# A change to a kernel

A Trainium2 kernel in raw Bass. Each change is traced through the code before it is run; then its result is given, and at the end why.

## The inputs

From the reference program:

~~~python
D_MODEL = 2048
BATCH = 1
SEQ = 256
DEPTH = 1
RET_HEADS = 8
RET_DK = 128
RET_DV = 256
RET_CHUNK = 128
ROPE_BASE = 10000.0
SWA_Q_HEADS = 16
SWA_KV_HEADS = 4
SWA_HEAD_DIM = 64
SWA_WINDOW = 128
SWA_BLOCK = 128
D_FF = 5632
CONV_WIDTH = 3
RMS_EPS = 1e-6
RET_QK_W = RET_HEADS * RET_DK
RET_V_W = RET_HEADS * RET_DV
SWA_Q_W = SWA_Q_HEADS * SWA_HEAD_DIM
SWA_KV_W = SWA_KV_HEADS * SWA_HEAD_DIM
IN_WIDTHS = (RET_QK_W, RET_QK_W, RET_V_W, RET_V_W, SWA_Q_W, SWA_KV_W, SWA_KV_W, D_MODEL, D_MODEL)
IN_WIDTH = sum(IN_WIDTHS)
IN_SPLITS = tuple(int(s) for s in np.cumsum(IN_WIDTHS)[:-1])
kernel_name = "hybrid_retention_swa_sink_convffn"
_drawn_inputs = setup_inputs
def setup_inputs(seed: int = 0) -> dict:
    key = jax.random.key(seed)
    ks = jax.random.split(key, 16)
    f = jnp.float32
    L = DEPTH
    def nrm(k, shape, scale):
        return jax.random.normal(k, shape, f) * scale
    return {
        "x": jax.random.normal(ks[0], (BATCH, SEQ, D_MODEL), f),
        "g_pre_mix": 1.0 + nrm(ks[1], (L, D_MODEL), 0.02),
        "w_in": nrm(ks[2], (L, D_MODEL, IN_WIDTH), D_MODEL ** -0.5),
        "w_ret_o": nrm(ks[3], (L, RET_V_W, D_MODEL), RET_V_W ** -0.5),
        "w_swa_o": nrm(ks[4], (L, SWA_Q_W, D_MODEL), SWA_Q_W ** -0.5),
        "w_out": nrm(ks[5], (L, D_MODEL, D_MODEL), D_MODEL ** -0.5),
        "swa_sinks": nrm(ks[6], (L, SWA_Q_HEADS), 0.5),
        "g_post_mix": 1.0 + nrm(ks[7], (L, D_MODEL), 0.02),
        "g_pre_ffn": 1.0 + nrm(ks[8], (L, D_MODEL), 0.02),
        "w_up": nrm(ks[9], (L, D_MODEL, 2 * D_FF), D_MODEL ** -0.5),
        "conv_w": nrm(ks[10], (L, CONV_WIDTH, 2 * D_FF), CONV_WIDTH ** -0.5),
        "conv_b": nrm(ks[11], (L, 2 * D_FF), 0.01),
        "w_down": nrm(ks[12], (L, D_FF, D_MODEL), D_FF ** -0.5),
        "g_post_ffn": 1.0 + nrm(ks[13], (L, D_MODEL), 0.02),
    }
def setup_inputs(seed=0):
    import zlib
    import numpy as np
    out = dict(_drawn_inputs(seed))
    spreads = {}
    factors = {'swa_sinks': 5.094,
     'g_post_mix': 3.433,
     'g_pre_ffn': 3.452,
     'conv_b': 6.883,
     'g_post_ffn': 4.806}
    for name, (base, spread) in spreads.items():
        noise = np.random.default_rng([zlib.crc32(name.encode()), seed]).standard_normal(out[name].shape)
        drawn = base * np.exp(spread * noise) if base else spread * noise
        out[name] = __import__('jax').numpy.asarray(drawn.astype(out[name].dtype))
    for name, factor in factors.items():
        out[name] = (out[name] * factor).astype(out[name].dtype)
    return out
~~~

## The kernel

This version passes the check below. Parts that the changes do not touch are left out, as marked.

~~~python
from contextlib import ExitStack
import numpy as np
import concourse.bass as bass
from concourse import mybir
ALU = mybir.AluOpType
ACT = mybir.ActivationFunctionType
AX = mybir.AxisListType
F32 = mybir.dt.float32
F32R = mybir.dt.float32r
I32 = mybir.dt.int32
P = 128
D_MODEL = 2048
SEQ = 256
TT = SEQ // P
KT = D_MODEL // P
RET_HEADS, RET_DK, RET_DV = 8, 128, 256
SWA_HEADS, SWA_KV, SWA_DH, WINDOW = 16, 4, 64, 128
D_FF = 5632
EPS = 1e-6
NB = 512
CHUNK = 2048
HALF = CHUNK // 2
RAW_SLOTS = 4
# ... lines 24 to 26 left out
RQ_AT = SV_AT + SWA_KV * SWA_DH
RK_AT = RQ_AT + RET_HEADS * RET_DK
RV_AT = RK_AT + RET_HEADS * RET_DK
SQ_AT = RV_AT + RET_HEADS * RET_DV
RG_AT = SQ_AT + SWA_HEADS * SWA_DH
GR_AT = RG_AT + RET_HEADS * RET_DV
GS_AT = GR_AT + D_MODEL
PROJ_W = GS_AT + D_MODEL
PROJ_BLOCKS = PROJ_W // NB
G_MERGE = PROJ_BLOCKS
# ... lines 37 to 39 left out
G_DOWN = G_UP + UP_GROUPS
DOWN_GROUPS = D_FF // (4 * P)
GROUPS = G_DOWN + DOWN_GROUPS
# ... lines 43 to 51 stand in the diff
def fill_bank(f):
    return 4 + f % 4
def build(nc, weights, x, g_pre, g_ffn, g_post_mix, g_post_ffn, sinks, conv, ident, decay, rope, band, out):
    with ExitStack() as ctx:
        base = (nc.sbuf_base + 31) // 32 * 32
        def place(name, shape, dt, at):
            return nc.alloc_sbuf_tensor_at(name, shape, dt, offset=base + at)
        def sem(name):
            return ctx.enter_context(nc.semaphore(name))
        RAW_AT = 0
        HI_AT = RAW_AT + RAW_SLOTS * CHUNK * 4
        LO_AT = HI_AT + HALF_SLOTS * HALF * 4
        XT_AT = LO_AT + HALF_SLOTS * HALF * 4
        NAT0_AT = XT_AT + KT * 2 * SEQ * 4
        NAT1_AT = NAT0_AT + PROJ_W * 4
        X_AT = NAT1_AT + PROJ_W * 4
        SMALL_AT = X_AT + TT * D_MODEL * 4
        raw = place("raw", [P, RAW_SLOTS, CHUNK], F32, RAW_AT)
        w_hi = place("w_hi", [P, HALF_SLOTS, HALF], F32R, HI_AT)
        w_lo = place("w_lo", [P, HALF_SLOTS, HALF], F32R, LO_AT)
        xt = place("xt", [P, KT, 2, SEQ], F32R, XT_AT)
        nat = place("nat", [P, TT, PROJ_W], F32, NAT0_AT)
        x_in = place("x_in", [P, TT, D_MODEL], F32, X_AT)
# ... lines 75 to 77 left out
        swa_qk = place("swa_qk", [P, 2, TT, P], F32, X_AT + 12288)
        swa_qk_t = place("swa_qk_t", [P, 2, SEQ], F32, X_AT + 14336)
# ... lines 80 to 86 left out
        gate_t = place("gate_t", [P, 2, TT, NB], F32, NAT0_AT + RQ_AT * 4)
        swa_xt = place("swa_xt", [P, 8, 2, SEQ], F32R, X_AT)
# ... lines 89 to 100 left out
        def tile(name, shape):
            at, size = small[0], 4 * int(np.prod(shape[1:]))
# ... lines 103 to 109 left out
        x_ss = tile("x_ss", [P, TT])
        x_rms = tile("x_rms", [P, TT])
        ret_ss = tile("ret_ss", [P, RET_HEADS, TT])
        ret_rms = tile("ret_rms", [P, RET_HEADS, TT])
# ... lines 114 to 125 left out
        x2_rms = tile("x2_rms", [P, TT])
        down_ss = tile("down_ss", [P, TT, 4])
        rs_v = tile("rs_v", [P, RET_HEADS * TT])
# ... lines 129 to 135 stand in the diff
        gain_mix_landed = sem("gain_mix_landed")
        gain_ffn_landed = sem("gain_ffn_landed")
        raw_landed = [sem(f"raw_landed{i}") for i in range(RAW_SLOTS)]
        hi_ready = sem("hi_ready")
        lo_ready = sem("lo_ready")
        weights_used = sem("weights_used")
        fill_done = sem("fill_done")
# ... lines 143 to 148 stand in the diff
        qk_rotated = sem("qk_rotated")
        swa_staged = sem("swa_staged")
        ret_t_done = sem("ret_t_done")
# ... lines 152 to 157 left out
        swa_t_copied = sem("swa_t_copied")
# ... lines 159 to 162 left out
        swa_pt_copied = sem("swa_pt_copied")
        swa_av_done = sem("swa_av_done")
        swa_out = sem("swa_out")
# ... lines 166 to 172 stand in the diff
        x2_ready = sem("x2_ready")
        x2_squared = sem("x2_squared")
        diag_ready = sem("diag_ready")
# ... lines 176 to 186 left out
        def pair(f):
            return ps[:, fill_bank(f), :].rearrange("p (q t) -> p q t", q=2)
        def mix_view(kt, n, part):
            at = (kt % 8) * 2 * SEQ
# ... lines 191 to 215 stand in the diff
                    sp.dma_start(raw[:, j, :], wv[bass.ds(g, 1), j].rearrange("a p n -> p (a n)"))\
                      .then_inc(raw_landed[j], 16)
            ov = out.rearrange("(t p) n -> p t n", p=P)
            for t in range(TT):
                for c in range(2):
                    cols = slice(c * 1024, (c + 1) * 1024)
                    sp.wait_ge(result, 2 * t + c + 1)
                    sp.dma_start(ov[:, t, cols], y_out[:, t, cols]).then_inc(stored, 16)
            sp.wait_ge(stored, 16 * 2 * TT)
        @block.gpsimd
        def _(pool):
# ... lines 227 to 238 stand in the diff
                lo = qk[:, :, :, bass.ds(RET_DK * s, 64)]
                hi = qk[:, :, :, bass.ds(RET_DK * s + 64, 64)]
                for n, (half, table) in enumerate(((lo, 0), (hi, 1), (lo, 1), (hi, 0))):
                    last = pool.tensor_tensor(rot_tmp[:, n], half, rope_sb[:, table], ALU.mult)
                last.then_inc(pool_order, 1)
                pool.wait_ge(pool_order, s + 1)
# ... lines 245 to 253 stand in the diff
            def heads(i, first):
                for u in range(2):
                    s = 2 * i + u
                    if not (first and u == 0):
# ... lines 258 to 266 stand in the diff
            pool.wait_ge(ret_gated, 4)
            pool.dma_start(nat[:, :, RG_AT:GR_AT], x.rearrange("(t p) n -> p t n", p=P))\
                .then_inc(x_again_landed, 16)
            pool.wait_ge(weights_used, H_OUT)
            pool.dma_start(gain_mix[:], g_post_mix).then_inc(gain_mix_landed, 16)
            pool.wait_ge(fill_done, FILL_H2 + 8)
            pool.dma_start(gain_ffn[:], g_post_ffn).then_inc(gain_ffn_landed, 16)
# ... lines 274 to 281 stand in the diff
                                     raw[:, k // 2, (k % 2) * HALF:(k % 2 + 1) * HALF],
                                     ACT.Copy).then_inc(hi_ready, 1)
            def high(f, scale=1.0, gain=None):
                act.wait_ge(fill_done, f + 1)
                if gain is None:
                    nc.scalar.activation(fill_target(f, 0), pair(f), ACT.Copy, scale=scale)\
                        .then_inc(fill_hi, 1)
                    return
                kt = 2 * (f % 8) if f < FILL_H2 else 2 * (f - FILL_H2)
                for q in range(2):
                    last = nc.scalar.activation(fill_target(f, 0)[:, q, :], pair(f)[:, q, :], ACT.Copy,
                                                scale=gain[:, kt + q:kt + q + 1])
                last.then_inc(fill_hi, 1)
            def evict(m, bank):
                act.wait_ge(weights_used, 8 * m + 8)
                for t in range(TT):
                    last = nc.scalar.activation(nat[:, t, bass.ds(NB * m, NB)], ps[:, bank + t, :],
                                                ACT.Copy, scale=x_rms[:, t:t + 1])
                last.then_inc(z_free, 1)
            act.wait_ge(small_landed[1], 16)
# ... lines 302 to 307 stand in the diff
                for u in range(2):
                    for k in range(8):
                        split_hi(2 * i + 1 + u, k)
                        if k == 3:
                            evict(2 * i + u, 2 * u)
            with act.Fori(0, 4) as i:
                for u in range(2):
                    s = 2 * i + u
                    for k in range(8):
                        split_hi(2 * i + 11 + u, k)
                        if k == 3:
                            evict(2 * i + 10 + u, 2 * u)
                            act.wait_ge(ret_t_done, s + 1)
# ... lines 321 to 328 stand in the diff
                                for t, cols in ((0, slice(0, P)), (1, slice(P, 3 * P))):
                                    j = 2 * a + t
                                    nc.scalar.activation(swa_p[:, a, cols], swa_p[:, a, cols], ACT.Exp,
                                                         bias=swa_neg[:, j:j + 1], scale=SWA_DH ** -0.5,
                                                         accum_out=swa_sum[:, j:j + 1])
                            nc.scalar.activation(swa_se[:], swa_sd[:], ACT.Exp).then_inc(swa_exp, 1)
                        if k == 6:
                            act.wait_ge(ret_av_done, s + 1)
                            for t in range(TT):
                                nc.scalar.activation(qk_t[:, t, :], ps[:, 4, t * RET_DV:(t + 1) * RET_DV],
                                                     ACT.Square, accum_out=ret_ss[:, bass.ds(s, 1), t])
                            nc.scalar.activation(nat[:, :, bass.ds(RV_AT + RET_DV * s, RET_DV)],
                                                 ps[:, 4, :].rearrange("p (t v) -> p t v", t=TT),
                                                 ACT.Copy).then_inc(ret_out, 1)
                        if k == 7:
                            act.wait_ge(swa_pt_done, s + 1)
# ... lines 345 to 362 stand in the diff
                    if n == 0:
                        if k == 3:
                            evict(PROJ_BLOCKS - 1, 0)
                            act.wait_ge(weights_used, H_MERGE)
# ... lines 367 to 377 stand in the diff
            def squares(half, done_at, dst, banks, ss, signal):
                act.wait_ge(weights_used, done_at)
                for b, bank in enumerate(banks):
                    nb = 2 * half + b
                    for t in range(TT):
                        nc.scalar.activation(dst(t, nb), ps[:, bank + t, :], ACT.Square,
                                             accum_out=ss[:, t, nb:nb + 1]).then_inc(signal, 1)
            def mixed_out(t, nb):
                return nat[:, t, GS_AT + NB * nb:GS_AT + NB * (nb + 1)]
            for p_ in range(2):
                for k in range(16):
# ... lines 389 to 391 left out
                    if p_ == 1 and k == 3:
                        act.wait_ge(mixed_ready, 4)
# ... lines 394 to 397 left out
            for t in range(TT):
                act.wait_ge(x2_ready, t + 1)
                nc.scalar.activation(nat[:, t, GS_AT:PROJ_W], x2[:, t, :], ACT.Square,
                                     accum_out=x2_ss[:, t:t + 1]).then_inc(x2_squared, 1)
# ... lines 402 to 411 left out
            def up_group_out(i, k, bank):
                if k == 3:
                    act.wait_ge(weights_used, H_UP + 8 * i + 8)
                    nc.scalar.activation(up_lo[:], ps[:, bank:bank + 4, SEQ:2 * SEQ], ACT.Copy)\
                        .then_inc(up_low, 1)
                if k == 4:
# ... lines 418 to 422 left out
                    last.then_inc(tap0, 1)
# ... lines 424 to 458 left out
            for nb in range(4):
                act.wait_ge(weights_used, H_DOWN + 80 + 2 * nb + 2)
                for t in range(TT):
                    nc.scalar.activation(y_out[:, t, nb * NB:(nb + 1) * NB], ps[:, 2 * nb + t, :], ACT.Square,
                                         accum_out=down_ss[:, t, nb:nb + 1]).then_inc(down_squared, 1)
        @block.vector
        def _(dve):
            chain = [0]
            def link(ins):
                ins.then_inc(order, 1)
                chain[0] = chain[0] + 1
                dve.wait_ge(order, chain[0])
            def split_lo(g, k):
                dve.wait_ge(hi_ready, 8 * g + k + 1)
                nc.vector.tensor_tensor(w_lo[:, k % HALF_SLOTS, :],
                                        raw[:, k // 2, (k % 2) * HALF:(k % 2 + 1) * HALF],
                                        w_hi[:, k % HALF_SLOTS, :].bitcast(F32), ALU.subtract)\
                    .then_inc(lo_ready, 1)
            def low(f, scale=1.0, gain=None):
                dve.wait_ge(fill_hi, f + 1)
                hi = fill_target(f, 0).bitcast(F32)
                if gain is None:
                    nc.vector.scalar_tensor_tensor(out=fill_target(f, 1), in0=pair(f), scalar=scale, in1=hi,
                                                   op0=ALU.mult, op1=ALU.subtract).then_inc(fill_lo, 1)
                    return
                kt = 2 * (f % 8) if f < FILL_H2 else 2 * (f - FILL_H2)
                for q in range(2):
                    last = nc.vector.scalar_tensor_tensor(
                        out=fill_target(f, 1)[:, q, :], in0=pair(f)[:, q, :],
                        scalar=gain[:, kt + q:kt + q + 1], in1=hi[:, q, :],
                        op0=ALU.mult, op1=ALU.subtract)
                last.then_inc(fill_lo, 1)
            def rsqrt(y, ss, n, width):
                v, t = rs_v[:, 0:n], rs_t[:, 0:n]
                link(nc.vector.tensor_scalar(v, ss, 1.0 / width, EPS, ALU.mult, ALU.add))
                link(nc.vector.tensor_scalar(y.bitcast(I32), v.bitcast(I32), -0.5, RSQRT_MAGIC,
                                             ALU.mult, ALU.add))
                for _ in range(3):
                    link(nc.vector.tensor_tensor(t, y, y, ALU.mult))
                    link(nc.vector.tensor_tensor(t, t, v, ALU.mult))
                    link(nc.vector.tensor_scalar(t, t, -0.5, 1.5, ALU.mult, ALU.add))
                    link(nc.vector.tensor_tensor(y, y, t, ALU.mult))
            dve.wait_ge(small_landed[1], 16)
# ... lines 502 to 515 stand in the diff
                for k in range(8):
                    split_lo(g, k)
            dve.wait_ge(tables_landed[0], 16)
# ... lines 519 to 521 left out
            start = chain[0]
            with dve.Fori(0, 4) as i:
                for u in range(2):
# ... lines 525 to 555 left out
                    for a in range(2):
                        for t in range(TT):
                            j = 2 * a + t
                            last = nc.vector.tensor_scalar(
                                nat[:, t, bass.ds(SQ_AT + P * s + SWA_DH * a, SWA_DH)],
                                ps[:, 6, SWA_DH * j:SWA_DH * (j + 1)], swa_rden[:, j:j + 1], None, ALU.mult)
                    last.then_inc(swa_out, 1)
            chain[0] = start + 8 * LINKS
            dve.wait_ge(ret_out, RET_HEADS)
# ... lines 565 to 598 stand in the diff
                for k in range(12):
                    split_lo(G_MERGE + (12 * n + k) // 8, (12 * n + k) % 8)
                    if n == 0:
# ... lines 602 to 619 stand in the diff
                    for t in range(TT):
                        dve.wait_ge(out_squared, 4 * half + 2 * b + t + 1)
                        nc.vector.tensor_tensor(nat[:, t, GS_AT + NB * nb:GS_AT + NB * (nb + 1)],
                                                ps[:, bank + t, :], gain_mix[:, NB * nb:NB * (nb + 1)],
                                                ALU.mult).then_inc(out_scaled, 1)
            for p_ in range(2):
                for k in range(16):
# ... lines 627 to 633 stand in the diff
                        dve.wait_ge(gain_mix_landed, 16)
                        scale_out(0, (2, 4))
            for k in range(4):
                split_lo(G_UP, k)
            scale_out(1, (0, 6))
            link(nc.vector.tensor_reduce(tot_ss[:], out_ss[:], AX.X, ALU.add))
# ... lines 640 to 642 left out
            for t in range(TT):
                nc.vector.scalar_tensor_tensor(out=x2[:, t, :], in0=nat[:, t, GS_AT:PROJ_W],
                                               scalar=out_rms[:, t:t + 1], in1=nat[:, t, RG_AT:GR_AT],
                                               op0=ALU.mult, op1=ALU.add).then_inc(x2_ready, 1)
            dve.wait_ge(x2_squared, 2)
            rsqrt(x2_rms[:], x2_ss[:], TT, D_MODEL)
            for t in range(TT):
                last = nc.vector.tensor_scalar(diag[:, t, :], ident_sb[:], x2_rms[:, t:t + 1], None, ALU.mult)
            last.then_inc(diag_ready, 1)
# ... lines 652 to 662 left out
            def up_group_out(i, k, bank):
                if k == 3:
                    dve.wait_ge(up_low, i + 1)
                    nc.vector.tensor_tensor(up_pad[:, :, 2:SEQ + 2], ps[:, bank:bank + 4, 0:SEQ], up_lo[:],
                                            ALU.add).then_inc(up_free, 1)
                if k == 5:
# ... lines 669 to 677 left out
                    last.then_inc(taps, 1)
                if k == 7:
                    dve.wait_ge(gelu, i + 1)
                    nc.vector.tensor_tensor(y_t[:, bass.ds(2 * i, 2), :], conv_o[:, 0:2, :], gelu_o[:],
                                            ALU.mult).then_inc(y_ready, 1)
# ... lines 683 to 723 left out
            for t in range(TT):
                for c in range(2):
                    cols = slice(c * 1024, (c + 1) * 1024)
                    nc.vector.scalar_tensor_tensor(out=y_out[:, t, cols], in0=y_out[:, t, cols],
                                                   scalar=out_rms[:, t:t + 1], in1=x2[:, t, cols],
                                                   op0=ALU.mult, op1=ALU.add).then_inc(result, 1)
        @block.tensor
        def _(pe):
            mm = nc.tensor.matmul
            def products(h, k, left, bank, first, last, wait=None):
                if wait is not None:
                    pe.wait_ge(*wait)
                pe.wait_ge(lo_ready, h + 1)
                hi, lo = w_hi[:, k % HALF_SLOTS, :], w_lo[:, k % HALF_SLOTS, :]
                for q in range(2):
                    cols = slice(q * NB, (q + 1) * NB)
                    for t in range(TT):
                        o = ps[:, bank + t, :]
                        mm(o, left(q, 0, t), hi[:, cols], start=first and q == 0, stop=False,
                           skip_group_check=True)
                        mm(o, left(q, 0, t), lo[:, cols], start=False, stop=False, skip_group_check=True)
                        ins = mm(o, left(q, 1, t), hi[:, cols], start=False, stop=last and q == 1,
                                 skip_group_check=True)
                ins.then_inc(weights_used, 1)
            def from_xt(kt0):
                return lambda q, part, t: xt[:, kt0 + q, part, t * P:(t + 1) * P]
            def fill(f, source, diagonal=None):
                if f >= 4:
                    pe.wait_ge(fill_lo, f - 3)
                for q in range(2):
                    for t in range(TT):
                        o = ps[:, fill_bank(f), q * SEQ + t * P:q * SEQ + (t + 1) * P]
                        if diagonal is None:
                            ins = nc.tensor.transpose(o, source(q, t), ident_sb[:])
                        else:
# ... lines 759 to 766 stand in the diff
            for k in range(8):
                if k < 7:
                    fill_x(k + 1)
                products(k, k, from_xt(2 * k), 0, k == 0, k == 7, wait=(fill_lo, k + 1))
            def projection(m, k, bank):
                wait = (z_free, m) if k == 0 else None
                products(8 * m + k, k, from_xt(2 * k), bank, k == 0, k == 7, wait=wait)
            with pe.Fori(0, 5) as i:
# ... lines 775 to 781 stand in the diff
                        at = w * SEQ + t * P
# ... lines 783 to 789 stand in the diff
                ins.then_inc(swa_t_done, 1)
            def scores(s):
                pe.wait_ge(ret_t_copied, s + 1)
                mm(ps[:, 6, 0:SEQ], qk_t[:, 1, 0:P], qk_t[:, 0, :], start=True, stop=True)
                mm(ps[:, 6, SEQ:3 * P], qk_t[:, 1, P:SEQ], qk_t[:, 0, P:SEQ], start=True, stop=True)\
                    .then_inc(ret_s_done, 1)
                pe.wait_ge(swa_t_copied, s + 1)
                for a in range(2):
                    rows = slice(64 * a, 64 * a + 64)
# ... lines 799 to 810 left out
            def window_transposes(s):
                pe.wait_ge(swa_exp, s + 1)
                for a in range(2):
                    for j in range(3):
                        cols = slice(j * P, (j + 1) * P)
                        ins = nc.tensor.transpose(ps[:, 7 - 2 * a, cols], swa_p[:, a, cols], ident_sb[:])
                ins.then_inc(swa_pt_done, 1)
            def window_out(s, kv):
                pe.wait_ge(swa_pt_copied, s + 1)
                v = [nat[:, t, bass.ds(SV_AT + SWA_DH * kv, SWA_DH)] for t in range(TT)]
                for a in range(2):
                    o = [ps[:, 6, SWA_DH * (2 * a + t):SWA_DH * (2 * a + t + 1)] for t in range(TT)]
# ... lines 823 to 826 left out
            with pe.Fori(0, 4) as i:
                for u in range(2):
# ... lines 829 to 835 stand in the diff
                            retention_out(s)
                        if k == 4:
                            window_transposes(s)
# ... lines 839 to 886 stand in the diff
                    kt0 = 4 * group + 2 * e
# ... lines 888 to 897 stand in the diff
                             lambda q, part, t: mix_view(kt0 + q, 1, part)[:, 0, t * P:(t + 1) * P],
                             banks[b], group == 0 and e == 0, group == 3 and e == 1,
                             wait=(fill_lo, FILL_MIX + kt0 // 2 + 1) if p_ == 0 else None)
            def up_half(i, k, bank):
                if k == 0 and not (isinstance(i, int) and i == 0):
# ... lines 903 to 905 left out
                kt0 = k % 4 * 4
                for q in range(4):
                    kt = kt0 + q
                    for f in range(2):
                        o = ps[:, bank + 2 * (k // 4) + f, :]
                        cols = slice(q * 2 * P + f * P, q * 2 * P + (f + 1) * P)
# ... lines 912 to 915 left out
                ins.then_inc(weights_used, 1)
# ... lines 917 to 921 left out
            for k in range(8):
# ... lines 923 to 925 left out
                if k < 4:
                    pe.wait_ge(fill_lo, FILL_H2 + 2 * k + 2)
# ... lines 928 to 950 left out
def _tables():
# ... lines 952 to 961 left out
    q, k = np.arange(P)[:, None], np.arange(P)[None, :]
    same = np.where(k <= q, 0.0, MASKED)
    before = np.where(k > q, 0.0, MASKED)
    band = np.concatenate([same, before, same], axis=1).astype(np.float32)
    return np.eye(P, dtype=np.float32), decay, rope, band
def _weight_stream(w_in, w_ret_o, w_swa_o, w_out, w_up, w_down):
    def blocks(w):
        k, n = w.shape
# ... lines 970 to 976 stand in the diff
    parts.append(up.transpose(4, 3, 0, 2, 1, 5))
    down = w_down.reshape(DOWN_GROUPS, 4, P, 4, NB)
    parts.append(down.transpose(0, 3, 2, 1, 4))
    return np.concatenate([a.reshape(-1, P, CHUNK) for a in parts], axis=0)
def kernel(x, g_pre_mix, w_in, w_ret_o, w_swa_o, w_out, swa_sinks, g_post_mix,
# ... lines 982 to 1006 left out
~~~

## The check

Each version is built for the chip and then run in the instruction-level simulator with its race detector on. The run must end, and the outputs must be finite and agree with the reference within bounds. A version can fail by a data race, a semaphore race, a deadlock, NaN or inf, wrong values, a read of memory that it has not written, or a refusal by the build. The simulator fills memory that was never written with NaN and refuses most reads of bytes that still belong to an earlier tile.

## Change 1, to the kernel above

~~~diff
--- before.py
+++ after.py
@@ -43,9 +43,9 @@
 H_MERGE, H_OUT, H_UP, H_DOWN = (8 * g for g in (G_MERGE, G_OUT, G_UP, G_DOWN))
 FF_TILES = D_FF // P
 FILL_H = 0
-FILL_RET = FILL_H + KT // 2
-FILL_SWA = FILL_RET + KT // 2
-FILL_MIX = FILL_SWA + 4
+FILL_SWA = FILL_H + KT // 2
+FILL_RET = FILL_SWA + 4
+FILL_MIX = FILL_RET + KT // 2
 FILL_H2 = FILL_MIX + KT // 2
 MASKED = -3.0e38
 RSQRT_MAGIC = float(0x5F3759DF)
@@ -129,7 +129,8 @@
         rs_t = tile("rs_t", [P, RET_HEADS * TT])
         diag = place("diag", [P, TT, P], F32, NAT0_AT + RG_AT * 4 - 2048)
         ps = ctx.enter_context(nc.psum_tensor("ps", [P, 8, NB], F32))
-        x_landed = [sem(f"x_landed{i}") for i in range(4)]
+        x_landed = [sem(f"x_landed{i}") for i in range(8)]
+        first_landed = [sem(f"first_landed{i}") for i in range(8)]
         small_landed = [sem(f"small_landed{i}") for i in range(5)]
         tables_landed = [sem(f"tables_landed{i}") for i in range(3)]
         x_again_landed = sem("x_again_landed")
@@ -143,6 +144,7 @@
         fill_hi = sem("fill_hi")
         fill_lo = sem("fill_lo")
         order = sem("order")
+        x_squared = sem("x_squared")
         x_rms_ready = sem("x_rms_ready")
         z_free = sem("z_free")
         pool_order = sem("pool_order")
@@ -166,7 +168,7 @@
         gate_tanh = sem("gate_tanh")
         ret_gated = sem("ret_gated")
         swa_gate_tanh = sem("swa_gate_tanh")
-        ret_merged = sem("ret_merged")
+        swa_merged = sem("swa_merged")
         mixed_ready = sem("mixed_ready")
         out_squared = sem("out_squared")
         out_scaled = sem("out_scaled")
@@ -191,25 +193,21 @@
             v = mix_t[:, kt // 8, at:at + n * 2 * SEQ].rearrange("p (q l t) -> p q l t", q=n, l=2)
             return v[:, :, part, :]
         def fill_target(f, part):
-            if f < FILL_SWA:
-                b = (f % 8) * 2
-                return xt[:, b:b + 2, part, :]
-            if f < FILL_MIX:
-                b = (f - FILL_SWA) * 2
-                return swa_xt[:, b:b + 2, part, :]
-            if f < FILL_H2:
+            if FILL_MIX <= f < FILL_H2:
                 return mix_view((f - FILL_MIX) * 2, 2, part)
-            b = (f - FILL_H2) * 2
-            return xt[:, b:b + 2, part, :]
+            target, start = ((xt, FILL_H) if f < FILL_SWA else (swa_xt, FILL_SWA) if f < FILL_RET
+                             else (xt, FILL_RET) if f < FILL_MIX else (xt, FILL_H2))
+            b = (f - start) * 2
+            return target[:, b:b + 2, part, :]
         block = ctx.enter_context(nc.Block())
         @block.sync
         def _(sp):
             xv = x.rearrange("(t p) n -> p t n", p=P)
             wv = weights.rearrange("(g j) p n -> g j p n", j=RAW_SLOTS)
-            for j in range(RAW_SLOTS):
-                cols = slice(j * NB, (j + 1) * NB)
-                sp.dma_start(x_in[:, :, cols], xv[:, :, cols]).then_inc(x_landed[j], 16)
-                sp.dma_start(raw[:, j, :], wv[0, j]).then_inc(raw_landed[j], 16)
+            for k in range(8):
+                cols, part = slice(2 * P * k, 2 * P * (k + 1)), slice(k % 2 * HALF, (k % 2 + 1) * HALF)
+                sp.dma_start(x_in[:, :, cols], xv[:, :, cols]).then_inc(x_landed[k], 16)
+                sp.dma_start(raw[:, k // 2, part], wv[0, k // 2][:, part]).then_inc(first_landed[k], 16)
             with sp.Fori(1, GROUPS) as g:
                 for j in range(RAW_SLOTS):
                     sp.wait_ge(lo_ready, 8 * g + 2 * j - 6)
@@ -227,12 +225,12 @@
             for k, (dst, src) in enumerate(((ident_sb, ident), (g_pre_sb, g_pre), (g_ffn_sb, g_ffn),
                                             (sinks_sb, sinks), (conv_sb, conv))):
                 pool.dma_start(dst[:], src).then_inc(small_landed[k], 16)
-            pool.wait_ge(fill_done, FILL_RET)
+            pool.wait_ge(fill_done, FILL_H + KT // 2)
             pool.wait_ge(x_rms_ready, 1)
             for k, (dst, src) in enumerate(((decay_sb, decay), (rope_sb, rope), (band_sb, band))):
                 pool.dma_start(dst[:], src).then_inc(tables_landed[k], 16)
             pool.wait_ge(tables_landed[1], 16)
-            pool.wait_ge(z_free, 12)
+            pool.wait_ge(z_free, 6)
             qk = nat[:, :, RQ_AT:RV_AT].rearrange("p t (w c) -> p w t c", w=2)
             step = [0]
             def rotate(s):
@@ -245,9 +243,9 @@
                 pool.tensor_tensor(qk_rot[:, :, :, 0:64], rot_tmp[:, 0], rot_tmp[:, 1], ALU.subtract)
                 pool.tensor_tensor(qk_rot[:, :, :, 64:128], rot_tmp[:, 2], rot_tmp[:, 3], ALU.add)\
                     .then_inc(qk_rotated, 1)
-            def stage(s, kv):
-                pool.tensor_copy(swa_qk[:, 0], nat[:, :, bass.ds(SQ_AT + P * s, P)])
-                for a in range(2):
+            def stage(s, kv, with_k):
+                last = pool.tensor_copy(swa_qk[:, 0], nat[:, :, bass.ds(SQ_AT + P * s, P)])
+                for a in range(2 * with_k):
                     last = pool.tensor_copy(swa_qk[:, 1, :, 64 * a:64 * a + 64],
                                             nat[:, :, bass.ds(SK_AT + SWA_DH * kv, SWA_DH)])
                 last.then_inc(swa_staged, 1)
@@ -258,9 +256,11 @@
                         pool.wait_ge(ret_t_done, s)
                         pool.wait_ge(qk_rotated, s)
                     rotate(s)
+                    if first:
+                        pool.wait_ge(z_free, 11 + u)
                     if not (first and u == 0):
                         pool.wait_ge(swa_t_done, s)
-                    stage(s, i)
+                    stage(s, i, u == 0)
             heads(0, True)
             with pool.Fori(1, 4) as i:
                 heads(i, False)
@@ -274,8 +274,10 @@
         @block.scalar
         def _(act):
             def split_hi(g, k):
-                if k % 2 == 0:
-                    act.wait_ge(raw_landed[k // 2], 16 * (g + 1))
+                if isinstance(g, int) and g == 0:
+                    act.wait_ge(first_landed[k], 16)
+                elif k % 2 == 0:
+                    act.wait_ge(raw_landed[k // 2], 16 * g)
                 if not (isinstance(g, int) and 8 * g + k < HALF_SLOTS):
                     act.wait_ge(weights_used, 8 * g + k - (HALF_SLOTS - 1))
                 nc.scalar.activation(w_hi[:, k % HALF_SLOTS, :],
@@ -302,6 +304,8 @@
             for k in range(8):
                 high(FILL_H + k, gain=g_pre_sb)
                 split_hi(0, k)
+            nc.scalar.activation(nat[:, 1, GS_AT:PROJ_W], x_in[:, 1, :], ACT.Square,
+                                 accum_out=x_ss[:, 1:2]).then_inc(x_squared, 1)
             nc.scalar.activation(swa_se[:, 0:1], g_pre_sb[:, 0:1], ACT.Copy).then_inc(z_free, 1)
             act.wait_ge(x_rms_ready, 1)
             with act.Fori(0, 5) as i:
@@ -321,8 +325,9 @@
                             nc.scalar.activation(qk_t[:], ps[:, 4, :].rearrange("p (w t) -> p w t", w=2),
                                                  ACT.Copy).then_inc(ret_t_copied, 1)
                             act.wait_ge(swa_t_done, s + 1)
-                            nc.scalar.activation(swa_qk_t[:], ps[:, 5, :].rearrange("p (w t) -> p w t", w=2),
-                                                 ACT.Copy).then_inc(swa_t_copied, 1)
+                            new = SEQ * (2 - u)
+                            nc.scalar.activation(swa_qk_t[:].rearrange("p w t -> p (w t)")[:, 0:new],
+                                                 ps[:, 5, 0:new], ACT.Copy).then_inc(swa_t_copied, 1)
                         if k == 4:
                             act.wait_ge(swa_max, s + 1)
                             for a in range(2):
@@ -345,18 +350,19 @@
                             for a in range(2):
                                 last = nc.scalar.activation(swa_pt[:, a, :], ps[:, 7 - 2 * a, 0:3 * P], ACT.Copy)
                             last.then_inc(swa_pt_copied, 1)
-            with act.Fori(0, 2) as i:
-                for u in range(2):
-                    j = 2 * i + u
-                    for k in range(8):
-                        split_hi(2 * i + 19 + u, k)
-                        if k == 3:
-                            evict(2 * i + 18 + u, 2 * u)
-                            act.wait_ge(z_free, j + 17)
-                            nc.scalar.activation(gate_t[:, u], nat[:, :, bass.ds(RG_AT + NB * j, NB)],
-                                                 ACT.Tanh, scale=0.5).then_inc(gate_tanh, 1)
-                            gr = nat[:, :, bass.ds(GR_AT + NB * j, NB)]
-                            nc.scalar.activation(gr, gr, ACT.Tanh, scale=0.5)
+            for j in range(4):
+                for k in range(8):
+                    split_hi(19 + j, k)
+                    if k == 3:
+                        evict(18 + j, 2 * (j % 2))
+                        high(FILL_SWA + j)
+                    if k == 4:
+                        act.wait_ge(z_free, j + 17)
+                        nc.scalar.activation(gate_t[:, j % 2], nat[:, :, RG_AT + NB * j:RG_AT + NB * (j + 1)],
+                                             ACT.Tanh, scale=0.5).then_inc(gate_tanh, 1)
+                    if k == 5:
+                        gr = nat[:, :, GR_AT + NB * j:GR_AT + NB * (j + 1)]
+                        nc.scalar.activation(gr, gr, ACT.Tanh, scale=0.5)
             for n in range(4):
                 for k in range(12):
                     split_hi(G_MERGE + (12 * n + k) // 8, (12 * n + k) % 8)
@@ -367,11 +373,9 @@
                         if 3 <= k <= 6:
                             high(FILL_RET + 2 * (k - 3))
                             high(FILL_RET + 2 * (k - 3) + 1)
-                        if 7 <= k <= 10:
-                            high(FILL_SWA + k - 7)
                     elif k in (5, 6):
                         high(FILL_MIX + 2 * (n - 1) + k - 5, scale=0.5)
-                    if k == 8:
+                    if k == 6:
                         act.wait_ge(z_free, PROJ_BLOCKS + 1)
                         gs = nat[:, :, GS_AT + NB * n:GS_AT + NB * (n + 1)]
                         nc.scalar.activation(gs, gs, ACT.Tanh, scale=0.5).then_inc(swa_gate_tanh, 1)
@@ -502,14 +506,10 @@
             for k in range(8):
                 low(FILL_H + k, gain=g_pre_sb)
                 split_lo(0, k)
-                if k == 3:
-                    for j in range(4):
-                        dve.wait_ge(x_landed[j], 16)
-                if k in (4, 5):
-                    t = k - 4
-                    link(nc.vector.tensor_tensor_reduce(
-                        out=nat[:, t, GS_AT:PROJ_W], in0=x_in[:, t, :], in1=x_in[:, t, :], scale=1.0,
-                        scalar=0.0, op0=ALU.mult, op1=ALU.add, accum_out=x_ss[:, t:t + 1]))
+            link(nc.vector.tensor_tensor_reduce(
+                out=nat[:, 0, GS_AT:PROJ_W], in0=x_in[:, 0, :], in1=x_in[:, 0, :], scale=1.0,
+                scalar=0.0, op0=ALU.mult, op1=ALU.add, accum_out=x_ss[:, 0:1]))
+            dve.wait_ge(x_squared, 1)
             rsqrt(x_rms[:], x_ss[:], TT, D_MODEL)
             nc.vector.tensor_copy(x_ss[:], x_rms[:]).then_inc(x_rms_ready, 1)
             with dve.Fori(1, 11) as g:
@@ -565,34 +565,39 @@
             rr = ret_rms[:].rearrange("p h t -> p (h t)")
             rsqrt(rr, ret_ss[:].rearrange("p h t -> p (h t)"), RET_HEADS * TT, RET_DV)
             link(nc.vector.tensor_scalar(rr, rr, 0.5, None, ALU.mult))
-            start = chain[0]
-            with dve.Fori(0, 2) as i:
-                for u in range(2):
-                    j = 2 * i + u
-                    chain[0] = 2 * i + (start + u)
-                    for k in range(8):
-                        split_lo(2 * i + 19 + u, k)
-                        if k == 4:
-                            dve.wait_ge(gate_tanh, j + 1)
-                            rg = nat[:, :, bass.ds(RG_AT + NB * j, NB)]
-                            link(nc.vector.scalar_tensor_tensor(out=rg, in0=gate_t[:, u], scalar=1.0, in1=rg,
-                                                                op0=ALU.add, op1=ALU.mult))
-                        if k == 6:
-                            for a in range(2):
-                                for t in range(TT):
-                                    ret = nat[:, t, bass.ds(RV_AT + NB * j + RET_DV * a, RET_DV)]
-                                    last = nc.vector.scalar_tensor_tensor(
-                                        out=ret, in0=ret, scalar=ret_rms[:, bass.ds(2 * j + a, 1), t],
-                                        in1=nat[:, t, bass.ds(RG_AT + NB * j + RET_DV * a, RET_DV)],
-                                        op0=ALU.mult, op1=ALU.mult)
-                            last.then_inc(ret_gated, 1)
-            chain[0] = start + 4
+            for j in range(4):
+                for k in range(8):
+                    split_lo(19 + j, k)
+                    if k == 3:
+                        low(FILL_SWA + j)
+                    if k == 4:
+                        dve.wait_ge(gate_tanh, j + 1)
+                        rg = nat[:, :, RG_AT + NB * j:RG_AT + NB * (j + 1)]
+                        link(nc.vector.scalar_tensor_tensor(out=rg, in0=gate_t[:, j % 2], scalar=1.0, in1=rg,
+                                                            op0=ALU.add, op1=ALU.mult))
+                    if k == 6:
+                        for a in range(2):
+                            for t in range(TT):
+                                at = NB * j + RET_DV * a
+                                ret = nat[:, t, RV_AT + at:RV_AT + at + RET_DV]
+                                last = nc.vector.scalar_tensor_tensor(
+                                    out=ret, in0=ret, scalar=ret_rms[:, 2 * j + a, t:t + 1],
+                                    in1=nat[:, t, RG_AT + at:RG_AT + at + RET_DV],
+                                    op0=ALU.mult, op1=ALU.mult)
+                        last.then_inc(ret_gated, 1)
+            def gates(n):
+                return (nat[:, :, GR_AT + NB * n:GR_AT + NB * (n + 1)],
+                        nat[:, :, GS_AT + NB * n:GS_AT + NB * (n + 1)])
             def merge_swa(n):
+                dve.wait_ge(weights_used, H_MERGE + 12 * n + 4)
+                dve.wait_ge(swa_gate_tanh, n + 1)
+                gs = gates(n)[1]
+                nc.vector.scalar_tensor_tensor(out=gs, in0=gs, scalar=1.0, in1=ps[:, 2:4, :],
+                                               op0=ALU.add, op1=ALU.mult).then_inc(swa_merged, 1)
+            def merge_ret(n):
                 dve.wait_ge(weights_used, H_MERGE + 12 * n + 12)
-                dve.wait_ge(swa_gate_tanh, n + 1)
-                gs = nat[:, :, GS_AT + NB * n:GS_AT + NB * (n + 1)]
-                gr = nat[:, :, GR_AT + NB * n:GR_AT + NB * (n + 1)]
-                link(nc.vector.scalar_tensor_tensor(out=gs, in0=gs, scalar=1.0, in1=ps[:, 0:2, :],
+                gr, gs = gates(n)
+                link(nc.vector.scalar_tensor_tensor(out=gr, in0=gr, scalar=1.0, in1=ps[:, 0:2, :],
                                                     op0=ALU.add, op1=ALU.mult))
                 nc.vector.tensor_tensor(gr, gr, gs, ALU.add).then_inc(mixed_ready, 1)
             for n in range(4):
@@ -602,18 +607,13 @@
                         if 3 <= k <= 6:
                             low(FILL_RET + 2 * (k - 3))
                             low(FILL_RET + 2 * (k - 3) + 1)
-                        if 7 <= k <= 10:
-                            low(FILL_SWA + k - 7)
                     else:
                         if k == 3:
-                            merge_swa(n - 1)
+                            merge_ret(n - 1)
                         if k in (5, 6):
                             low(FILL_MIX + 2 * (n - 1) + k - 5, scale=0.5)
-                dve.wait_ge(weights_used, H_MERGE + 12 * n + 8)
-                gr = nat[:, :, GR_AT + NB * n:GR_AT + NB * (n + 1)]
-                link(nc.vector.scalar_tensor_tensor(out=gr, in0=gr, scalar=1.0, in1=ps[:, 2:4, :],
-                                                    op0=ALU.add, op1=ALU.mult))
-                nc.vector.tensor_copy(rs_t[:, 0:1], rs_v[:, 0:1]).then_inc(ret_merged, 1)
+                    if k == 8:
+                        merge_swa(n)
             def scale_out(half, banks):
                 for b, bank in enumerate(banks):
                     nb = 2 * half + b
@@ -627,7 +627,7 @@
                     split_lo(G_OUT + 2 * p_ + k // 8, k % 8)
                     if p_ == 0:
                         if k == 3:
-                            merge_swa(3)
+                            merge_ret(3)
                         if k in (5, 6):
                             low(FILL_MIX + 6 + k - 5, scale=0.5)
                     elif k == 5:
@@ -759,8 +759,7 @@
                             ins = mm(o, source(q, t), diagonal[:, t, :], start=True, stop=True)
                 ins.then_inc(fill_done, 1)
             def fill_x(b):
-                if b % 2 == 0:
-                    pe.wait_ge(x_landed[b // 2], 16)
+                pe.wait_ge(x_landed[b], 16)
                 fill(FILL_H + b, lambda q, t: x_in[:, t, (2 * b + q) * P:(2 * b + q + 1) * P])
             pe.wait_ge(small_landed[0], 16)
             fill_x(0)
@@ -775,7 +774,7 @@
                 for u in range(2):
                     for k in range(8):
                         projection(2 * i + 1 + u, k, 2 * (1 - u))
-            def transposes(s):
+            def transposes(s, with_k):
                 pe.wait_ge(qk_rotated, s + 1)
                 for w in range(2):
                     for t in range(TT):
@@ -783,7 +782,7 @@
                         ins = nc.tensor.transpose(ps[:, 4, at:at + P], qk_rot[:, w, t, :], ident_sb[:])
                 ins.then_inc(ret_t_done, 1)
                 pe.wait_ge(swa_staged, s + 1)
-                for w in range(2):
+                for w in range(1 + with_k):
                     for t in range(TT):
                         at = w * SEQ + t * P
                         ins = nc.tensor.transpose(ps[:, 5, at:at + P], swa_qk[:, w, t, :], ident_sb[:])
@@ -829,7 +828,7 @@
                     s = 2 * i + u
                     for k in range(8):
                         if k == 0:
-                            transposes(s)
+                            transposes(s, u == 0)
                         if k == 1:
                             scores(s)
                         if k == 3:
@@ -839,48 +838,38 @@
                         if k == 5:
                             window_out(s, i)
                         projection(2 * i + 11 + u, k, 2 * (1 - u))
-            with pe.Fori(0, 2) as i:
-                for u in range(2):
-                    for k in range(8):
-                        projection(2 * i + 19 + u, k, 2 * (1 - u))
             def fill_heads(f):
-                at = RV_AT + (f - FILL_RET) * 2 * P if f < FILL_SWA else SQ_AT + (f - FILL_SWA) * 2 * P
+                at = RV_AT + (f - FILL_RET) * 2 * P if f >= FILL_RET else SQ_AT + (f - FILL_SWA) * 2 * P
                 fill(f, lambda q, t: nat[:, t, at + q * P:at + (q + 1) * P])
+            pe.wait_ge(swa_out, SWA_HEADS // 2)
+            for j in range(4):
+                for k in range(8):
+                    if k == 0:
+                        fill_heads(FILL_SWA + j)
+                    projection(19 + j, k, 2 * (1 - j % 2))
             def fill_mix(f):
                 at = GR_AT + (f - FILL_MIX) * 2 * P
                 pe.wait_ge(mixed_ready, (f - FILL_MIX) // 2 + 1)
                 fill(f, lambda q, t: nat[:, t, at + q * P:at + (q + 1) * P])
             pe.wait_ge(ret_gated, 4)
-            pe.wait_ge(swa_out, SWA_HEADS // 2)
             for n in range(4):
                 for k in range(12):
-                    if n == 0:
-                        if k < 4:
-                            fill_heads(FILL_RET + 2 * k)
-                            fill_heads(FILL_RET + 2 * k + 1)
-                        elif k < 8:
-                            fill_heads(FILL_SWA + k - 4)
-                    elif k in (2, 3):
+                    if n == 0 and k < 4:
+                        fill_heads(FILL_RET + 2 * k)
+                        fill_heads(FILL_RET + 2 * k + 1)
+                    if n > 0 and k in (2, 3):
                         fill_mix(FILL_MIX + 2 * (n - 1) + k - 2)
                     if k == 0:
-                        if n == 0:
-                            pe.wait_ge(z_free, PROJ_BLOCKS)
-                        else:
-                            pe.wait_ge(ret_merged, n)
-                    if k == 8:
-                        if n == 0:
-                            pe.wait_ge(z_free, PROJ_BLOCKS + 1)
-                        else:
-                            pe.wait_ge(mixed_ready, n)
+                        pe.wait_ge(*((z_free, PROJ_BLOCKS) if n == 0 else (swa_merged, n)))
+                    if k == 4:
+                        pe.wait_ge(*((z_free, PROJ_BLOCKS + 1) if n == 0 else (mixed_ready, n)))
                     h = H_MERGE + 12 * n + k
-                    if k < 8:
-                        products(h, k, from_xt(2 * k), 2, k == 0, k == 7,
-                                 wait=(fill_lo, FILL_RET + k + 1) if n == 0 else None)
+                    if k < 4:
+                        products(h, k, lambda q, part, t: swa_xt[:, 2 * k + q, part, t * P:(t + 1) * P],
+                                 2, k == 0, k == 3, wait=(fill_lo, FILL_SWA + k + 1) if n == 0 else None)
                     else:
-                        kt0 = 2 * (k - 8)
-                        products(h, k, lambda q, part, t: swa_xt[:, kt0 + q, part, t * P:(t + 1) * P], 0,
-                                 k == 8, k == 11,
-                                 wait=(fill_lo, FILL_SWA + k - 8 + 1) if n == 0 else None)
+                        products(h, k, from_xt(2 * (k - 4)), 0, k == 4, k == 11,
+                                 wait=(fill_lo, FILL_RET + k - 4 + 1) if n == 0 else None)
             for p_, banks in enumerate(((2, 4), (0, 6))):
                 for k in range(16):
                     group, b, e = k // 4, k // 2 % 2, k % 2
@@ -888,10 +877,7 @@
                     if p_ == 0 and k in (2, 3):
                         fill_mix(FILL_MIX + 6 + k - 2)
                     if k == 0:
-                        if p_ == 0:
-                            pe.wait_ge(ret_merged, 4)
-                        else:
-                            pe.wait_ge(mixed_ready, 4)
+                        pe.wait_ge(*((swa_merged, 4) if p_ == 0 else (mixed_ready, 4)))
                     if k == 2:
                         pe.wait_ge(fill_lo, FILL_MIX + 6 + 2 * p_)
                     products(H_OUT + 16 * p_ + k, k,
@@ -970,7 +956,7 @@
         return w.reshape(k // (4 * P), 4, P, n // NB, NB).transpose(3, 0, 2, 1, 4)
     order = [14, 0, 1, 2, 3, 4, 5, 6, 7, 12, 13, 8, 9, 10, 11, 15, 16, 17, 18, 19, 20, 21, 22]
     parts = [blocks(w_in)[order]]
-    parts.append(np.concatenate([blocks(w_ret_o), blocks(w_swa_o)], axis=1))
+    parts.append(np.concatenate([blocks(w_swa_o), blocks(w_ret_o)], axis=1))
     o = blocks(w_out)
     parts.append(o.reshape(2, 2, *o.shape[1:]).transpose(0, 2, 1, 3, 4, 5))
     up = w_up.reshape(2, 8, P, 2, UP_GROUPS, 256)
~~~

### Trace

1. Hunks in order.
   - Constants: FILL_SWA=8, FILL_RET=12, FILL_MIX=20, FILL_H2=28. The last two are unchanged.
   - Semaphores: x_landed grows to 8; first_landed[8] and x_squared are new; ret_merged becomes swa_merged.
   - fill_target is rewritten.
   - sync: the first loads are split into eight x slices and eight raw halves.
   - pool: the z_free wait drops from 12 to 6, with new z_free waits of 11+u; `stage` gets with_k.
   - scalar: split_hi waits change, a Square of x row t=1 is added, the swa_qk_t copy is partial, the gating loop is unrolled with SWA fills in it, and the SWA gate tanh moves to k==6.
   - vector: one square reduction goes, gating is unrolled, and merge_swa/merge_ret swap roles.
   - tensor: K transposes run only at u==0, SWA fills move to blocks 19..22, and the merge runs SWA first (k 0..3, bank 2) then RET (k 4..11, bank 0).
   - Weight stream: swa_o comes before ret_o.

2. fill_target. f 0..7 gives xt b=0..14; 8..11 gives swa_xt b=0..6; 12..19 gives xt b=0..14; 20..27 gives mix_view; 28 and up gives xt. The banks are 4+f%4, and each fill waits fill_lo f-3, so f=12 (bank 4) waits for 9, which is low(8) of that same bank. Every range is covered once.

3. First loads. Slice k covers x columns 256k..256k+255, and fill_x(b) reads (2b+q)*128, the same range, after x_landed[b]. Raw half k goes to slot k//2, half k%2, exactly what split_hi(0,k) reads after first_landed[k]. For g=1 the SP loop is the first incrementer of raw_landed[j], giving 16, and the wait is 16*g=16. For g=10 both are 160. The overwrite at g=1 waits lo_ready 2+2j, so both halves of slot j have been read.

4. Removed waits: DVE lost x_landed[0..3]. Can the reduction read x_in too early? It follows low(7), which waits fill_hi 8, from ACT high(7) after fill_done 8, from PE after x_landed[0..7]. All slices have landed. ACT's Square stands behind the same fill_done 8. `dve.wait_ge(x_squared, 1)` precedes rsqrt, so x_ss[:,1] is present; the DVE half is linked. x_rms_ready now implies both reads of x_in ended, which protects the X region from pool.

5. Pool. rotate needs RQ and RK, blocks 1..4; evict(m) leaves z_free at m+2, so 6 is right. stage(0) reads SQ block 9 and needs 11; it waits 11. stage(1) waits 12, which also covers block 10 for s≥4. Could PE at block 11 starve? evict(9) needs weights_used 80 only, reached before block 11. No cycle. The placement of rot_tmp and the tables is on omitted lines; rotate starts behind fill_done 8, x_rms_ready and tables_landed[1], so x_in is free.

6. K reuse. s=2i and 2i+1 share kv=i. At u=1, `2 * with_k` is 0, `last` is the Q copy, PE transposes w=0 only, and ACT copies 256 columns of bank 5 into the first half of swa_qk_t. The K half sits at X_AT+15360..16384. After the x load, the printed writers there are this copy at u==0 and swa_xt later. Aliases on omitted lines cannot be judged. The Q overwrite follows swa_t_done s+1, issued by PE after the preceding reads. Bank 5's K columns are partly overwritten by the scores and then by window transposes, but nothing rereads them.

7. SWA fills during projections. PE waits swa_out 8, then writes banks 4..7. Is bank 4 still being read by ACT's ret_out copy of s=7? swa_out(7) follows swa_av_done, which follows swa_pt_copied 8, increments of ACT instructions issued after ret_out. The Trainium skill's PSUM page gives ScalarE a strict FIFO queue, so that read has ended. Banks 5 and 7 were read by the swa_pt copies, and bank 6 by DVE's swa_out multiplies. swa_xt overlays the scratch: PE reads precede fill_done in its own order, pool reads were waited through qk_rotated and swa_staged, and DVE reads precede swa_out. SQ is complete for 4×256 columns.

8. Progress for j=0. CHUNK buffers and nat leave room for at most four half slots in 224 KiB (176128 + 8192 per slot), so four is taken. ACT split_hi(19,3) waits weights_used 152, the end of block 18. evict(18) needs 152; high(8) needs fill_done 9, issued before block 19's products. DVE low(8) follows. PE projection 19 k=0 needs z_free 19 (evict 17). For j=3, block 22 uses bank 0 and needs z_free 22; evict(21) uses bank 2. Gate j waits z_free j+17, which is evict(15+j), the GR block. gate_t slot 0 at j=2 follows split_hi(21,4), weights_used 169, hence lo_ready 169 from DVE after its j=0 linked read.

9. Chain counts. DVE's links are now Python integers: one per j, one per merge_ret, one fewer at the start. `start + 8 * LINKS` still uses the actual start. The count stays matched.

10. Merge, n=0. PE k=0: fills 12, 13 (fill_lo 9, 10), z_free 23 (evict 21, bank 2), fill_lo 9. k=1: fills 14, 15 need 11, 12, both from the j loop. k=2: fill 16 needs 13, low(12) at DVE k=3; ACT gets there with weights_used H_MERGE, and DVE follows. k=3: fills 18, 19 need 15, 16, given at DVE k=4, for which ACT needs weights_used H+1 and fill_done 15, 16 (PE's fills 14, 15 at k=1). k=4: z_free 24, evict(22), bank 0. high(12) writes xt only after `act.wait_ge(weights_used, H_MERGE)`. No circular wait.

11. Merge, n=1 and n=3. PE k=0 waits swa_merged n, from DVE k=8 of the former n, which needs 12(n-1)+4 products. PE k=2 waits mixed_ready n; merge_ret(n-1) follows split_lo k=3, whose split_hi needs weights_used 12n, already there. Does merge_ret read gs before its unlinked write completes? Between them come split_lo instructions, and the linked gr operation is waited on `order`; VectorE's queue is strict FIFO, so the older gs write is finished. gr's tanh precedes swa_gate_tanh on ACT, which DVE waited on.

12. OUT: banks 2..3 need swa_merged 4; banks 0..1 need mixed_ready 4; banks 4..5 need fill_lo 26 and 6..7 need 28. Each wait is printed. xt is now read until k=11 of n=3; the next xt writes are H2 fills, after x2, hence after OUT.

13. Weights. axis=1 concatenation puts 2 swa chunks (4 halves) before 4 ret chunks (8 halves), matching k<4 and k-4. Start and stop flags are k==0/3 and 4/11. PE-side lambdas are called at once, so late binding of k does no harm.

14. Weighing: no fault was found. The riskiest new access is the fill into bank 4 and over the attention scratch in swa_xt before block 19; `pe.wait_ge(swa_out, SWA_HEADS // 2)` closes it. The remaining doubt is aliases on omitted lines. The forecast is a pass.

Verdict before the run: it passes the check (chance of passing: 85 in 100).

### Result

The version passed the check.

## Why change 1 passed

A near version deadlocked:

~~~text
DeadlockException: Deadlock detected!
simulate(): machine quiescent with 23 timeline(s) still parked — deadlock:
  core 0 I-1672: parked on SemWait { wait: SyncWait { sync_type: semaphore, id: 121, ant_name: Some("tables_landed0"), wait_mode: sem_ge_imm, wait_value: Some(16), wait_reg: None }, receive_overhead_ns: 11 }
  core 0 I-180: parked on SemWait { wait: SyncWait { sync_type: semaphore, id: 134, ant_name: Some("fill_done"), wait_mode: sem_ge_imm, wait_value: Some(12), wait_reg: None }, receive_overhead_ns: 8 }
[cut]
~~~

From that version to this one:

~~~diff
--- before.py
+++ after.py
@@ -226,5 +226,5 @@
                                             (sinks_sb, sinks), (conv_sb, conv))):
                 pool.dma_start(dst[:], src).then_inc(small_landed[k], 16)
-            pool.wait_ge(fill_done, FILL_RET)
+            pool.wait_ge(fill_done, FILL_H + KT // 2)
             pool.wait_ge(x_rms_ready, 1)
             for k, (dst, src) in enumerate(((decay_sb, decay), (rope_sb, rope), (band_sb, band))):
~~~

The easiest break is the renumbering of fills. `FILL_RET` moves from 8 to 12, and any wait that used it to mean "the eight x fills are done" must change too. On Pool that wait is now `pool.wait_ge(fill_done, FILL_H + KT // 2)`, a wait for 8, which PE's fills 0 to 7 supply.

The near version kept `pool.wait_ge(fill_done, FILL_RET)`, a wait for 12. Fills 8 to 11 come from `fill_heads(FILL_SWA + j)`, behind `pe.wait_ge(swa_out, SWA_HEADS // 2)`. Head output needs Pool's rotation (`qk_rotated`) and the tables, both of which Pool supplies after its wait. That is a cycle: Pool waits for PE's ninth to twelfth fill, and PE waits for Pool.

The message fits: one timeline is parked on `fill_done` at 12, which is Pool's wait (ACT's `high(FILL_SWA + 3)` also waits for 12, but it comes after `high(FILL_SWA)`, whose fill PE never issues in this cycle), and another on `tables_landed0` at 16, likely `dve.wait_ge(tables_landed[0], 16)`, which only Pool's DMA increments. The lines that differ are exactly that Pool wait.

In the kernel before the change, `FILL_RET` was `FILL_H + KT // 2`, also 8, so the old spelling was safe there. The deciding rule comes from the code: a count must be reachable by increments that do not depend on anything the waiter issues after the wait. The simulator pass does not settle behaviour on a chip; not run.

The trace in hindsight. The forecast was right. Step 5 carries the deciding fact, with rotation "behind fill_done 8", and its wait for 6 on `z_free` recounts correctly. But step 1 omits the rewritten Pool wait, and no step asks what the old name would now mean.

Step 8 is false: "at most four half slots in 224 KiB". 229376 - 176128 = 53248 bytes, which holds six slots of 8192. The step gives no ground that yields four. About 208 KiB usable would: 212992 - 176128 = 36864. So would the slot index `k % HALF_SLOTS`, which matches the wait `8 * g + k - (HALF_SLOTS - 1)` across groups only if the count divides 8. The value of `HALF_SLOTS` is not printed, so the step's `split_hi` waits of 152 and 169 rest on that guess; the 152 of `evict(18)` does not.

Steps 5 and 6 leave aliases on left-out lines, and step 7 leans on the left-out `swa_av_done` lines. The pass settles those doubts for the checker only.

To carry over. When a change reorders numbered fills, recompute every wait that spells its count with a renumbered constant, and check that the engine supplying that count does not first need something the waiter issues later.
